# A change to a kernel

A Trainium2 kernel in raw Bass. Each change is traced through the code before it is run; then its result is given, and at the end why.

## The inputs

From the reference program:

~~~python
D_MODEL = 1024
BATCH = 1
SEQ = 256
DEPTH = 2
N_CONV_LAYERS = DEPTH // 2
N_MLA_LAYERS = DEPTH - N_CONV_LAYERS
CONV_WIDTH = 3
V_HEAD_DIM = 128
N_HEADS = D_MODEL // V_HEAD_DIM
QK_NOPE_DIM = 128
QK_ROPE_DIM = 64
KV_LORA_RANK = D_MODEL // 4
Q_LORA_RANK = 3 * D_MODEL // 8
D_FF = -(-8 * D_MODEL // (3 * 256)) * 256
ROPE_THETA = 10000.0
RMS_EPS = 1e-6
Q_BLOCK = 128
DEPTH_2 = 1
EPS = 1e-6
GRID_W = 64
D_MIX = D_MODEL
GLA_HEADS = 4
GLA_DK = 64
GLA_DV = 128
GLA_KEY_WIDTH = GLA_HEADS * GLA_DK
GLA_WIDTH = GLA_HEADS * GLA_DV
GLA_GATE_RANK = 16
GLA_GATE_NORM = 16.0
GLA_CHUNK = 64
ATT_HEADS = 8
ATT_KV_HEADS = 2
ATT_HEAD_DIM = 64
ATT_WIDTH = ATT_HEADS * ATT_HEAD_DIM
ATT_KV_WIDTH = ATT_KV_HEADS * ATT_HEAD_DIM
N_GROUPS = 8
EXPERTS_PER_GROUP = 8
N_EXPERTS = N_GROUPS * EXPERTS_PER_GROUP
TOP_K = 2
D_EXPERT = 512
MOE_BLOCK = 128
D_IN = 2336
_drawn_inputs = setup_inputs
def setup_inputs(seed=0):
    out = dict(first_inputs(seed))
    for name, value in second_inputs(seed + 1).items():
        if name != "x":
            out[name + "_2"] = value
    return out
def setup_inputs(seed=0):
    import zlib
    import numpy as np
    out = dict(_drawn_inputs(seed))
    spreads = {}
    factors = {'conv_ffn_norm_g': 3.571,
     'kv_norm_g': 6.471,
     'kv_latent_norm_g': 5.748,
     'mla_norm_g': 8.0,
     'mla_q_norm_g': 8.0,
     'mla_ffn_norm_g': 3.34,
     'gla_up_fwd_bias_2': 3.766,
     'gla_up_bwd_bias_2': 4.036,
     'gla_out_gain_2': 4.461,
     'q_norm_gain_2': 3.543,
     'k_norm_gain_2': 4.444,
     'att_out_gain_2': 4.831,
     'norm2_gain_2': 2.947,
     'b_group_2': 8.0,
     'b_expert_2': 7.219,
     'final_gain_2': 2.826}
    for name, (base, spread) in spreads.items():
        noise = np.random.default_rng([zlib.crc32(name.encode()), seed]).standard_normal(out[name].shape)
        drawn = base * np.exp(spread * noise) if base else spread * noise
        out[name] = __import__('jax').numpy.asarray(drawn.astype(out[name].dtype))
    for name, factor in factors.items():
        out[name] = (out[name] * factor).astype(out[name].dtype)
    return out
~~~

## The kernel

This version passes the check below. Parts that the changes do not touch are left out, as marked.

~~~python
import concourse.bass as bass
from concourse import mybir
import numpy as np
F32 = mybir.dt.float32
F32R = mybir.dt.float32r
I32 = mybir.dt.int32
U32 = mybir.dt.uint32
ALU = mybir.AluOpType
ACT = mybir.ActivationFunctionType
AX = mybir.AxisListType.X
P = 128
T = 256
TT = T // P
D = 1024
KD = D // P
EPS = 1e-6
DFF = 2816
JC = D // 256
# ... lines 19 to 22 left out
VD = 128
QR = 384
KVR = 256
GH, DK, DV, CH = 4, 64, 128, 64
NCH = T // CH
AH, AKV, AD = 8, 2, 64
# ... lines 29 to 34 left out
UNIT = 2048
RAW = 6
SPLIT = 3
# ... lines 38 to 40 left out
RING_AT = KEPT_AT + 2 * UNIT * 4
# ... lines 42 to 44 left out
N_FFN = 3 * JF
# ... lines 46 to 48 left out
U_WIN = U_FFN2 + N_FFN
N_WIN = 10
U_WOUT = U_WIN + N_WIN
U_MOE = U_WOUT + 4
ROWS = {}
# ... lines 54 to 69 left out
def shape_constants():
    c = np.zeros((P, NCONST), np.float32)
    def put(name, a):
        at, n = CONST[name]
# ... lines 74 to 86 left out
    for tt in range(TT):
        t = tt * P + p
        row, col = (t // 64).astype(np.float32), (t % 64).astype(np.float32)
        ang = np.concatenate([row[:, None] * inv, col[:, None] * inv], axis=1).astype(np.float32)
        at = CONST["ax_cos"][0] + 32 * tt
        c[:, at:at + 32] = np.cos(ang)
        at = CONST["ax_sin"][0] + 32 * tt
# ... lines 94 to 98 left out
def program(nc, a, consts_d, out):
    sems, chained = {}, {}
    def s(name):
        name = chained.get(name, name)
        if name not in sems:
            sems[name] = nc.alloc_semaphore(name)
        return sems[name]
    stages = {}
    for kind, runs in (
            ("acc", [(t, 2) for t in ("cv", "ffn1", "mla", "ffn2", "mix")]),
            ("ssq", [("cv", 2), ("ffn1", 2), ("mla", 2), ("latq", 1), ("latkv", 1), ("ffn2", 2), ("end1", 2), ("n1", 2), ("g", 1), ("a", 1),
                     ("n2", 2), ("end", 2)]),
            ("mean", [("cv", 2), ("ffn1", 1), ("mla", 1), ("latq", 1), ("latkv", 1), ("ffn2", 1), ("end1", 1), ("n1", 1), ("qkn", 1), ("g", 1),
                      ("a", 1), ("n2", 1), ("end", 2)]),
            ("rstd", [("cv", 2), ("ffn1", 1), ("mla", 1), ("latq", 1), ("latkv", 1), ("ffn2", 1), ("end1", 1), ("n1", 1), ("qkn", 1), ("g", 1),
# ... lines 114 to 123 stand in the diff
            stages[f"{tag}_{kind}"] = (f"all_{kind}", base)
            base += n
    for sem, runs in (
# ... lines 127 to 129 left out
        base = 0
        for tag, n in runs:
            stages[tag], chained[tag] = (sem, base), sem
            base += n
    def mark(name, n):
        sem, base = stages.get(name, (name, 0))
        return s(sem), base + n
# ... lines 137 to 141 left out
    raw = ring[:, 0:RAW, :]
    w_split = nc.alloc_sbuf_tensor_at("w_split", [P, SPLIT, 2, UNIT], F32R, offset=RING_AT + RAW * UNIT * 4)
# ... lines 144 to 148 left out
    at = nc.lookup_mloc(x_slots).addr
    xT_hi, xT_lo, xS_hi, xS_lo = (nc.alloc_sbuf_tensor_at(name, [P, KD, T], F32R, offset=at + 4 * UNIT * q)
# ... lines 151 to 157 left out
    ps = nc.alloc_psum_tensor("ps", [P, 8, 512], F32)
    def const(name):
        at, n = CONST[name]
        return cst[:, at:at + n]
    ident = const("ident")
    def col(name, i=0):
        return pcol[:, ROWS[name] + i:ROWS[name] + i + 1]
# ... lines 165 to 167 left out
    def bank(b, n=512, at=0):
        return ps[:, b, at:at + n]
    def num(u, i=None):
        return u if i is None else i * RAW + u
    def load(sp, u, unit, i=None):
        src, n = unit
        if u >= RAW:
            sp.wait_ge(s("raw_read"), num(u - RAW + 1, i))
        sp.dma_start(raw[:, u % RAW, 0:n], src).then_inc(s(f"raw_full{u % RAW}"), 16)
    def split_hi(act, u, n, i=None):
        rev = u // RAW + 1
        act.wait_ge(s(f"raw_full{u % RAW}"), 16 * rev if i is None else i * 16 + 16 * rev)
        if u >= SPLIT:
            act.wait_ge(s("used"), num(u - SPLIT + 1, i))
        act.activation(w_split[:, u % SPLIT, 0, 0:n], raw[:, u % RAW, 0:n], ACT.Copy).then_inc(s("hi_done"), 1)
    def split_lo(dve, u, n, i=None):
# ... lines 184 to 189 stand in the diff
        v = u % SPLIT
        return (w_split[:, v, 0, 0:k * c].rearrange("p (k c) -> p k c", k=k),
                w_split[:, v, 1, 0:k * c].rearrange("p (k c) -> p k c", k=k))
    def passes(pe, out_ap, stat_hi, stat_lo, mov_hi, mov_lo, first, last):
        pe.matmul(out_ap, stat_hi, mov_hi, start=first, stop=False, skip_group_check=True)
        pe.matmul(out_ap, stat_hi, mov_lo, start=False, stop=False, skip_group_check=True)
        return pe.matmul(out_ap, stat_lo, mov_hi, start=False, stop=last, skip_group_check=True)
    def keep_busy(pe, n, b):
        for _ in range(n):
            pe.matmul(bank(b), zeros[:, :], zeros[:, None, :].broadcast_to([P, 4, P]), start=True, stop=True, skip_group_check=True)
    def by_channel(pe, u, out_bank, x, i=None, ready=None):
        unit_ready(pe, u, i)
# ... lines 202 to 220 stand in the diff
                if between is not None and (tt, part) in ((0, 1), (1, 0)):
                    last.then_inc(s("all_acc"), 1)
                    if tt:
                        between()
        return last
    xT = (xT_hi, xT_lo)
    xS = (xS_hi, xS_lo)
    ACC = [[bank(4), bank(5)], [bank(6), bank(7)]]
    def clear_acc(pe, prev=None):
        if prev is not None:
            pe.wait_ge(*mark(f"{prev}_h", 3))
        for tt in range(TT):
# ... lines 233 to 246 left out
    size = [0] * U_MOE
# ... lines 248 to 251 left out
        size[u] = UNIT
# ... lines 253 to 255 left out
        size[u] = UNIT
# ... lines 257 to 262 left out
    def ahead_lo(dve, u):
        split_lo(dve, u + SPLIT, size[u + SPLIT])
# ... lines 265 to 284 left out
        for tt in range(TT):
# ... lines 286 to 289 left out
        pool.tensor_tensor(small[:, 4 + tt:5 + tt], small[:, 2 + tt:3 + tt], const("half")[:, 0:1], ALU.pow).then_inc(s("all_rstd"), 1)
    def norm_pool(pool, tag):
        for tt in range(TT):
# ... lines 293 to 300 left out
        for tt in range(TT):
# ... lines 302 to 304 left out
        for tt in range(TT):
# ... lines 306 to 310 left out
    def turn_rows(pe, prev, tag, tt, ks):
        pe.wait_ge(*mark(f"{prev}_h", 1 if tt == 0 else 2 + ks[0] // 4))
# ... lines 313 to 316 left out
    def first_rows(pe, prev, tag):
        return lambda: turn_rows(pe, prev, tag, 0, range(KD))
    def other_rows(pe, prev, tag):
        for ks in (range(4), range(4, KD)):
            turn_rows(pe, prev, tag, 1, ks)
# ... lines 322 to 329 stand in the diff
            else:
                dve.wait_ge(s("used"), units_done)
            src = ps[:, 4 + 2 * tt + at // 512:4 + 2 * tt + (at + n) // 512, :].rearrange("p b n -> p (b n)")
            dve.tensor_tensor(h[:, tt, at:at + n], h[:, tt, at:at + n], src, ALU.add).then_inc(s("all_h"), 1)
    def both_rstd_dve(dve, tag):
        dve.wait_ge(*mark(f"{tag}_ssq", 2))
        dve.tensor_scalar(small[:, 2:4], small[:, 0:2], 1.0 / D, EPS, ALU.mult, ALU.add).then_inc(s("all_mean"), 1)
        dve.wait_ge(*mark(f"{tag}_rstd", 1))
    def both_rstd_pool(pool, tag, at=4):
        pool.wait_ge(*mark(f"{tag}_mean", 1))
        pool.tensor_tensor(small[:, at:at + 2], small[:, 2:4], const("half")[:, 0:1].broadcast_to([P, 2]), ALU.pow).then_inc(s("all_rstd"), 1)
# ... lines 341 to 343 left out
        for tt in range(TT):
# ... lines 345 to 348 left out
        for tt in range(TT):
# ... lines 350 to 354 left out
    def rb2(n):
        return rb[:, None, :].broadcast_to([P, n, T])
# ... lines 357 to 376 stand in the diff
    OTHER_ROWS = [("ffn1_norm", "conv_ffn_norm_g"), ("kv_norm", "kv_norm_g"),
                  ("mla_norm", "mla_norm_g"), ("ffn2_norm", "mla_ffn_norm_g"), ("norm1", "norm1_gain_2"),
                  ("kv_latent", "kv_latent_norm_g"), ("q_norm", "mla_q_norm_g"),
# ... lines 380 to 383 left out
    def parameter_columns(pe, part, b):
# ... lines 385 to 389 left out
        pe.transpose(bank(b, n), work[0:n, ROW_AT + P * part:ROW_AT + P * part + P], ident[0:n, 0:n]).then_inc(s("pcol_T"), 1)
# ... lines 391 to 420 left out
    def conv_out(pe, j, u):
        pe.wait_ge(s("cv_alo"), j + 1)
        last = by_token(pe, u, ACC, (aT_hi[:, j % 2], aT_lo[:, j % 2]), [0, 1], 2, D, 512, False, j == JC - 1,
                        between=first_rows(pe, "cv", "ffn1") if j == JC - 1 else None)
# ... lines 425 to 457 left out
    def conv_dve(dve):
# ... lines 459 to 467 left out
        for j in range(JC):
# ... lines 469 to 492 left out
            dve.wait_ge(s("used"), u + 3)
# ... lines 494 to 498 left out
            if j == ROWS_AT:
# ... lines 500 to 502 left out
                gain = pcol[:, ROWS["norm1"]:ROWS["norm1"] + KD]
                dve.tensor_tensor(gain, gain, pcol[:, ROWS["final_norm"]:ROWS["final_norm"] + KD], ALU.mult).then_inc(s("norm1_gain"), 1)
            if j == JC - 1:
                a_lo()
# ... lines 507 to 513 stand in the diff
    FG = 4096
    def ffn_pe(pe, n, base):
        t = f"ffn{n}"
        prev, after = (("cv", "mla"), ("mla", "n1"))[n - 1]
        other_rows(pe, prev, t)
        def up(u, parity, i=None, ready=None):
# ... lines 520 to 526 left out
        def down(u, slot_j, jj, i=None, last_block=False):
            pe.wait_ge(s(f"{t}_alo"), jj)
            last = by_token(pe, u, ACC, (aT_hi[:, slot_j], aT_lo[:, slot_j]), [0, 1], 2, D, 512, False, last_block, i=i,
                            between=first_rows(pe, t, after) if last_block else None)
            last.then_inc(s("used"), 1)
        up(base, 0, ready=f"{t}x_lo")
# ... lines 533 to 537 left out
    def ffn_act(act, n, base, prev, gain):
# ... lines 539 to 543 left out
        def gate(jj):
            act.wait_ge(s(f"{t}_g"), jj)
            act.activation(wk(FG, 512), wk(FG + 1024, 512), ACT.Silu).then_inc(s(f"{t}_silu"), 1)
        def a_hi(slot_j, jj, used, i=None):
            act.wait_ge(s(f"{t}_a"), jj)
            if used is not None:
                act.wait_ge(s("used"), num(used, i))
# ... lines 551 to 553 left out
        ahead_hi(act, base + 1)
        gate(1)
        a_hi(0, 1, None)
        with act.Fori(0, (JF - 1) // 2) as i:
# ... lines 558 to 570 stand in the diff
        ahead_lo(dve, base - 1)
        rstd_rows_out(dve, t, RB_BANK)
# ... lines 573 to 583 stand in the diff
                dve.wait_ge(s(f"{t}_alo"), jj0)
            dve.tensor_tensor(two(wk(FG + 512, 512)), two(bank(2 * parity + 1)), rb2(2), ALU.mult).then_inc(s(f"{t}_u"), 1)
            dve.wait_ge(s(f"{t}_u"), jj)
            dve.wait_ge(s(f"{t}_silu"), jj)
            dve.tensor_tensor(wk(FG + 512, 512), wk(FG + 512, 512), wk(FG, 512), ALU.mult).then_inc(s(f"{t}_a"), 1)
        def a_lo(slot_j, jj):
            dve.wait_ge(s(f"{t}_ahi"), jj)
            dve.tensor_tensor(aT_lo[:, slot_j].rearrange("p f t -> p (f t)"), wk(FG + 512, 512),
# ... lines 592 to 608 stand in the diff
                                     small[:, first:first + count], 1.0 / width, EPS, ALU.mult, ALU.add)
        last.then_inc(s("all_mean"), 1)
        dve.wait_ge(*mark(f"{tag}_rstd", 1))
    def rstd_pool(pool, tag, at, n):
        pool.wait_ge(*mark(f"{tag}_mean", 1))
        pool.tensor_tensor(small[:, at + n:at + 2 * n], small[:, at:at + n],
                           const("half")[:, 0:1].broadcast_to([P, n]), ALU.pow).then_inc(s("all_rstd"), 1)
# ... lines 616 to 619 left out
    SM, PB, PT = 11648, 12416, 13184
# ... lines 621 to 629 left out
        for tt in range(TT):
# ... lines 631 to 646 left out
    def halves_rope(dve, x, dst, tt, groups):
# ... lines 648 to 656 left out
        dve_step(dve, dve.tensor_tensor(dst[:, :, 32:64], t[2], t[3], ALU.add))
    def mla_pe(pe):
        u = U_MLA
        other_rows(pe, "ffn1", "mla")
# ... lines 661 to 684 stand in the diff
                    m = [w[:, k, :].rearrange("p (h c) -> p h c", c=192)[:, :, NOPE:192] for w in (hi, lo)]
# ... lines 686 to 704 stand in the diff
            pe.wait_ge(s("qpe"), half + 1)
            for c in range(2):
                for tt in range(TT):
                    last = pe.transpose(bank(b, P, c * T + tt * P), wk(QPE + 512 * tt + 256 * half + c * P, P), ident)
            last.then_inc(s("qpe_T"), 1)
        def head(t):
            if t < HEADS:
                r = slice(64 * (t % 2), 64 * (t % 2) + 64)
                if t >= 2:
                    pe.wait_ge(s("sc_read"), t - 1)
                for tt in range(TT):
                    o = bank(t % 2, P * (tt + 1), P * tt)
                    qs = slice(T * t + P * tt, T * t + P * tt + P)
                    n = P * (tt + 1)
                    pe.matmul(o, work[:, QN + qs.start:QN + qs.stop], wk(KN + T * t, n), start=True, stop=False, skip_group_check=True)
                    last = pe.matmul(o, work[r, QPT + T * (t // 2) + P * tt:QPT + T * (t // 2) + P * tt + P],
                                     work[r, KPT:KPT + n], start=False, stop=True, skip_group_check=True)
                last.then_inc(s("scores"), 1)
            if 1 <= t <= HEADS:
                v = t - 1
                pe.wait_ge(s("probs"), v + 1)
                if v:
                    pe.wait_ge(s("pt_read"), v)
                for q in range(3):
                    last = pe.transpose(bank(2, P, q * P), wk(PB + 384 * (v % 2) + q * P, P), ident)
                last.then_inc(s("probs_T"), 1)
            if t >= 2:
                v = t - 2
                pe.wait_ge(s("pt_read"), v + 1)
                if v:
                    pe.wait_ge(s("at_lo"), v)
                o = T * (v % 2)
                pt = wk(PT + 384 * (v % 2), 384)
# ... lines 738 to 749 stand in the diff
        for c in range(2):
            for tt in range(TT):
                last = pe.transpose(bank(2, P, c * T + tt * P), wk(CL + 256 * tt + c * P, P), ident)
        last.then_inc(s("lat_T"), 1)
# ... lines 754 to 787 stand in the diff
        squares_act(act, "ffn1", "mla", 0)
        operand_act(act, "mlaq", "mla_T", NORM_BANKS, lambda k: col("mla_norm", k), xS)
        squares_act(act, "ffn1", "mla", 1)
        ahead_hi(act, u - 1)
        operand_act(act, "mlax", "mla_T", NORM_BANKS, lambda k: col("kv_norm", k), xT, also="mlaq_lo")
        def latent_squares(units, b, n, at):
            act.wait_ge(s("used"), units)
            act.wait_ge(*mark("mla_rstd", 1))
            for tt in range(TT):
                last = act.activation(wk(2048 + 512 * tt, n), bank(b + tt, n), ACT.Square, scale=small[:, 4 + tt:5 + tt], accum_out=small[:, at + tt:at + tt + 1])
            last.then_inc(s("all_ssq"), 1)
# ... lines 799 to 806 stand in the diff
        ahead_hi(act, u + 3)
# ... lines 808 to 815 stand in the diff
            act.activation(wk(QPT + 512 * half, 512), bank(b), ACT.Copy).then_inc(s("qpt"), 1)
        def head(t):
            if t < HEADS:
                m = 32 + 8 * (t % 2)
                act.wait_ge(s("smax"), t + 1)
                if t >= 2:
                    act.wait_ge(s("probs_T"), t - 1)
                for tt, (c0, n) in enumerate(((0, P), (P, T))):
                    last = act.activation(wk(PB + 384 * (t % 2) + c0, n), wk(SM + 384 * (t % 2) + c0, n), ACT.Exp,
                                          bias=small[:, m + 2 + tt:m + 3 + tt], scale=SCALE, accum_out=small[:, m + 4 + tt:m + 5 + tt])
                last.then_inc(s("exps"), 1)
            if 1 <= t <= HEADS:
                v = t - 1
                act.wait_ge(s("probs_T"), v + 1)
                if v >= 2:
                    act.wait_ge(s("att"), v - 1)
                act.activation(wk(PT + 384 * (v % 2), 384), bank(2, 384), ACT.Copy).then_inc(s("pt_read"), 1)
            if t >= 2:
                v = t - 2
                act.wait_ge(s("att"), v + 1)
# ... lines 836 to 860 stand in the diff
        head(9)
        for q in range(1, 3):
# ... lines 863 to 869 stand in the diff
        both_rstd_dve(dve, "mla")
        ahead_lo(dve, u)
        dve.wait_ge(*mark("latq_ssq", 1))
        rstd_dve(dve, "latq", [(8, 2, QR)], 12, 2)
        for tt in range(TT):
            last = dve.tensor_scalar(wk(CQ + QR * tt, QR), bank(4 + tt, QR), small[:, 14 + tt:15 + tt], small[:, 4 + tt:5 + tt],
# ... lines 876 to 883 stand in the diff
            dve.tensor_scalar(wk(CL + 256 * tt, 256), bank(6 + tt, KVR), small[:, 18 + tt:19 + tt], small[:, 4 + tt:5 + tt],
                              ALU.mult, ALU.mult)
# ... lines 886 to 888 left out
        for tt in range(TT):
# ... lines 890 to 892 left out
        last.then_inc(s("latents"), 1)
        def rotate(half, b):
# ... lines 895 to 897 left out
            dve.sem_inc(s("qpe"), 1)
        def values_read(unit, q):
            dve.wait_ge(s("used"), unit + 1)
            dve.tensor_copy(wk(VV, 2048).rearrange("p (t n) -> p t n", t=2)[:, :, 512 * q:512 * q + 512], ps[:, 6:8, :])\
                .then_inc(s("v_read"), 1)
        def head(t):
            if t < HEADS:
                m = 32 + 8 * (t % 2)
                sm = wk(SM + 384 * (t % 2), 384)
                dve.wait_ge(s("scores"), t + 1)
                if t >= 2:
                    dve.wait_ge(s("exps"), t - 1)
                dve.tensor_tensor(sm, bank(t % 2, 384), const("causal"), ALU.add).then_inc(s("sc_read"), 1)
                dve.wait_ge(s("sc_read"), t + 1)
                dve.tensor_reduce(small[:, m:m + 1], sm[:, 0:P], AX, ALU.max)
                dve_step(dve, dve.tensor_reduce(small[:, m + 1:m + 2], sm[:, P:384], AX, ALU.max))
                dve.tensor_scalar(small[:, m + 2:m + 4], small[:, m:m + 2], -SCALE, None, ALU.mult).then_inc(s("smax"), 1)
                dve.wait_ge(s("exps"), t + 1)
                dve_step(dve, dve.reciprocal(small[:, m + 6:m + 8], small[:, m + 4:m + 6]))
                pb = wk(PB + 384 * (t % 2), 384)
                dve.tensor_scalar(pb[:, 0:P], pb[:, 0:P], small[:, m + 6:m + 7], None, ALU.mult)
                dve.tensor_scalar(pb[:, P:384], pb[:, P:384], small[:, m + 7:m + 8], None, ALU.mult).then_inc(s("probs"), 1)
            if t >= 2:
                v = t - 2
                dve.wait_ge(s("at_hi"), v + 1)
                dve.tensor_tensor(xT_lo[:, v, :], bank(3, T, T * (v % 2)), xT_hi[:, v, :].bitcast(F32), ALU.subtract)\
# ... lines 924 to 944 stand in the diff
            head(t)
# ... lines 946 to 957 stand in the diff
        dve.tensor_scalar(small[:, 2:4], small[:, 0:2], 1.0 / D, EPS, ALU.mult, ALU.add).then_inc(s("all_mean"), 1)
        for tt in range(TT):
            dve.tensor_tensor(h[:, tt, :], h[:, tt, :], wk(GROW, D), ALU.mult).then_inc(s("gained"), 1)
# ... lines 961 to 964 left out
        dve.tensor_scalar(small[:, 22:24], small[:, 20:22], 1.0 / D, EPS, ALU.mult, ALU.add).then_inc(s("all_mean"), 1)
        for tt in range(TT):
# ... lines 967 to 970 left out
    def end1_act(act):
# ... lines 972 to 975 left out
        for tt in range(TT):
            act.wait_ge(s("gained"), tt + 1)
            act.activation(wk(D * tt, D), h[:, tt, :], ACT.Square, accum_out=small[:, 6 + tt:7 + tt]).then_inc(s("all_ssq"), 1)
# ... lines 979 to 981 left out
        pool.tensor_tensor(small[:, 24:26], small[:, 22:24], const("half")[:, 0:1].broadcast_to([P, 2]), ALU.pow).then_inc(s("all_rstd"), 1)
    GQ, GK, GV, SG, ZT, QK, AV = 2048, 2560, 3072, 4096, 5120, 5632, 6912
    A = [0, 1024] + [7168 + 1024 * q for q in range(7)]
# ... lines 985 to 990 left out
    def chunks(q, d):
# ... lines 992 to 994 left out
    def win_pe(pe):
# ... lines 996 to 999 left out
        def halves(unit, b, q):
            outs = [[bank(b + tt, 256, 256 * q)] for tt in range(TT)]
# ... lines 1002 to 1006 left out
        hi, lo = weights(u + 3, KD, 160)
# ... lines 1008 to 1031 left out
        for tt in range(TT):
# ... lines 1033 to 1036 left out
    def gla_scores_pe(pe):
        pe.wait_ge(*mark("qe_ke", 1))
        pe.wait_ge(*mark("sg_read", 1))
        for d in range(2):
            for n in range(NCH):
                for r in range(2):
                    for par in range(2):
# ... lines 1044 to 1046 left out
                        half = slice(64 * (n % 2), 64 * (n % 2) + 64)
# ... lines 1048 to 1076 left out
        for tt in range(TT):
# ... lines 1078 to 1082 left out
    def gla_past_pe(pe):
        for n in range(NCH):
            half = slice(64 * (n % 2), 64 * (n % 2) + 64)
# ... lines 1086 to 1105 left out
    def win_act(act):
# ... lines 1107 to 1111 left out
        for tt in range(TT):
            for r in range(2):
                dst = wk(QK + 640 * tt, 512).rearrange("p (i r c) -> p i r c", r=2, c=AD)[:, :, r, :]
# ... lines 1115 to 1127 left out
        act_step(act, act.activation(blk(5), blk(3), ACT.Exp, scale=-1.0))
# ... lines 1129 to 1132 left out
        for tt in range(TT):
# ... lines 1134 to 1142 left out
        act.activation(blk(6), blk(2), ACT.Exp, scale=-1.0).then_inc(s("e"), 1)
# ... lines 1144 to 1147 left out
        for tt in range(TT):
# ... lines 1149 to 1155 left out
        for at, first, n in parts:
# ... lines 1157 to 1159 left out
        for at, first, n in parts:
# ... lines 1161 to 1186 left out
        for tt in range(TT):
# ... lines 1188 to 1192 left out
        for tt in range(TT):
# ... lines 1194 to 1263 left out
    def gla_masked_dve(dve):
        dve.wait_ge(s("mask_room"), 1)
        dve.wait_ge(*mark("gscores", 1))
        for d in range(2):
            for half in range(2):
# ... lines 1269 to 1271 left out
                for par in range(2):
                    dst = work[rows, A[(3, 7)[d]]:A[(3, 7)[d]] + 1024].rearrange("p (g c) -> p g c", c=2 * P)[:, :, par * P + 64 * half:par * P + 64 * half + 64]
# ... lines 1274 to 1276 left out
    def gla_states_dve(dve):
# ... lines 1278 to 1281 left out
        for q in range(3):
            for d in range(2):
                n = q + 1 if d == 0 else 2 - q
                m = n - 1 if d == 0 else n + 1
                for r in range(2):
                    dst = wk(A[(5, 8)[d]] + 256 * (n - 1 if d == 0 else n) + DV * r, DV)
                    if q == 0:
                        last = dve.tensor_copy(dst, added(d, m, r))
                    else:
                        prev = wk(A[(5, 8)[d]] + 256 * (m - 1 if d == 0 else m) + DV * r, DV)
# ... lines 1292 to 1299 left out
        for tt in range(TT):
# ... lines 1301 to 1311 left out
    def gqa_pe(pe):
# ... lines 1313 to 1353 left out
            if t == 7:
                gla_out_pe(pe)
# ... lines 1356 to 1362 stand in the diff
        for c in range(4):
            for tt in range(TT):
                last = pe.transpose(bank(ON_BANK + c // 2, P, (c % 2) * T + P * tt), xw(ON + 512 * tt + P * c, P), ident)
# ... lines 1366 to 1372 stand in the diff
        for t in range(AH + 1):
            if t < AH:
# ... lines 1375 to 1383 left out
            if t >= 1:
# ... lines 1385 to 1388 left out
                act.activation(xw(PT2 + 512 * (v % 2), 512), bank(P_BANK), ACT.Copy).then_inc(s("apt_read"), 1)
            if t == 1:
                act.wait_ge(*mark("kl_T", 1))
                act.activation(blk(6), ps[:, 4:6, :].rearrange("p b n -> p (b n)"), ACT.Copy).then_inc(s("klt"), 1)
# ... lines 1393 to 1405 left out
        for tt in range(TT):
# ... lines 1407 to 1450 left out
        for tt in range(TT):
# ... lines 1452 to 1467 left out
        for tt in range(TT):
# ... lines 1469 to 1493 left out
        for tt in range(TT):
# ... lines 1495 to 1498 left out
        for tt in range(TT):
            m = 40 * tt
            act.activation(small[:, m + 31:m + 32], small[:, m + 30:m + 31], ACT.Exp).then_inc(s("vexp"), 1)
    def router_dve(dve):
# ... lines 1503 to 1513 left out
        tiles = range(TT)
# ... lines 1515 to 1548 left out
    def by_tile(at, n=1):
# ... lines 1550 to 1558 left out
        for tt in range(TT):
            last = dve.tensor_scalar(wk(GATE + NE * tt, NE), wk(ONE + 128 * tt, NE), by_tile(36)[:, tt, :], None, ALU.mult)
        dve_step(dve, last)
        for tt in range(TT):
# ... lines 1563 to 1615 left out
        at = RAW + 2 * ((U_WOUT + 1 + k - 6) % SPLIT)
# ... lines 1617 to 1816 left out
        def column(at, e, tt, n=1):
# ... lines 1818 to 1871 left out
        for tt in range(TT):
# ... lines 1873 to 1876 left out
        for tt in range(TT):
# ... lines 1878 to 1891 left out
    with nc.Block() as block:
        def load_rows(eng, names):
            for name, src in names:
                v = a[src]
                v = v.rearrange({1: "(k p) -> k p", 2: "a (k p) -> (a k) p", 3: "a b (k p) -> (a b k) p"}[len(v.shape)], p=P)
                first = names is FIRST_ROWS
# ... lines 1898 to 2054 left out
~~~

## The check

Each version is built for the chip and then run in the instruction-level simulator with its race detector on. The run must end, and the outputs must be finite and agree with the reference within bounds. A version can fail by a data race, a semaphore race, a deadlock, NaN or inf, wrong values, a read of memory that it has not written, or a refusal by the build. The simulator fills memory that was never written with NaN and refuses most reads of bytes that still belong to an earlier tile. The race detector takes semaphore waits and drains, with what follows from them, as order. Queue order serves between TensorE's matmuls and transposes, except in the row-tile case below; on another engine it does not order a compute instruction's write after an earlier compute instruction's read, whatever the distance. It also counts as data races, when nothing orders them, two engines on one PSUM bank and 32-partition quadrant, reads included; two matmuls from different row tiles of one tiling mode into one bank and quadrant; and two Pool instructions in which different Q7 cores both read or both write the same 16 partitions, the cores being counted from each operand's start partition. A wait on an engine's compute instruction covers its earlier compute instructions. Most reads of SBUF or PSUM bytes last written under another tensor's name are refused, padding included.

## Change 1, to the kernel above

~~~diff
--- before.py
+++ after.py
@@ -114,10 +114,10 @@
                       ("a", 1), ("n2", 1), ("end", 2)]),
             ("xn", [("cv", 2)]),
             ("T", [("cv", 4), ("ffn1", 4), ("mla", 4), ("ffn2", 4), ("n1", 4), ("n2", 4)]),
-            ("hi", [("cvx", 4), ("ffn1x", 4), ("mlaq", 4), ("mlax", 4), ("cq", 2), ("cl", 1), ("ffn2x", 4), ("n1x", 4), ("og", 2),
-                    ("mo", 2)]),
-            ("lo", [("cvx", 4), ("ffn1x", 4), ("mlaq", 4), ("mlax", 4), ("cq", 2), ("cl", 1), ("ffn2x", 4), ("n1x", 4), ("og", 2),
-                    ("mo", 2)]),
+            ("hi", [("cvx", 8), ("ffn1x", 8), ("mlaq", 8), ("mlax", 8), ("cq", 3), ("cl", 2), ("ffn2x", 8), ("n1x", 8), ("og", 4),
+                    ("mo", 4)]),
+            ("lo", [("cvx", 8), ("ffn1x", 8), ("mlaq", 8), ("mlax", 8), ("cq", 3), ("cl", 2), ("ffn2x", 8), ("n1x", 8), ("og", 4),
+                    ("mo", 4)]),
             ("h", [("cv", 3), ("ffn1", 3), ("mla", 3), ("ffn2", 3), ("mix", 3)])):
         base = 0
         for tag, n in runs:
@@ -184,6 +184,11 @@
         dve.wait_ge(s("hi_done"), num(u + 1, i))
         dve.tensor_tensor(w_split[:, u % SPLIT, 1, 0:n], raw[:, u % RAW, 0:n],
                           w_split[:, u % SPLIT, 0, 0:n].bitcast(F32), ALU.subtract).then_inc(s("raw_read"), 1)
+    def lo_half(dve, u, half):
+        n = size[u] // 2
+        at = slice(n * half, n * half + n)
+        dve.wait_ge(s("hi_done"), u + 1)
+        return dve.tensor_tensor(w_split[:, u % SPLIT, 1, at], raw[:, u % RAW, at], w_split[:, u % SPLIT, 0, at].bitcast(F32), ALU.subtract)
     def unit_ready(pe, u, i=None):
         pe.wait_ge(s("raw_read"), num(u + 1, i))
     def weights(u, k, c):
@@ -202,19 +207,19 @@
         hi, lo = weights(u, KD, 256)
         for f in range(2):
             for k in range(KD):
-                if ready is not None and f == 0 and k % 2 == 0:
-                    pe.wait_ge(*mark(ready, k // 2 + 1))
+                if ready is not None and f == 0:
+                    pe.wait_ge(*mark(ready, k + 1))
                 last = passes(pe, bank(out_bank, T, f * T), hi[:, k, f * P:(f + 1) * P], lo[:, k, f * P:(f + 1) * P],
                               x[0][:, k, :], x[1][:, k, :], k == 0, k == KD - 1)
         last.then_inc(s("used"), 1)
-    def by_token(pe, u, outs, x, chunks, k, c, n, first, last_unit, cols=None, i=None, between=None, ready=None):
+    def by_token(pe, u, outs, x, chunks, k, c, n, first, last_unit, cols=None, i=None, between=None, ready=None, tiles=range(TT)):
         unit_ready(pe, u, i)
         hi, lo = weights(u, k, c)
-        for tt in range(TT):
+        for tt in tiles:
             for part in range(len(outs[tt])):
                 for q, ch in enumerate(chunks):
-                    if ready is not None and tt == 0 and part == 0 and q % 2 == 0:
-                        pe.wait_ge(*mark(ready, ch // 2 + 1))
+                    if ready is not None and tt == 0 and part == 0:
+                        pe.wait_ge(*mark(ready, ch + 1))
                     cs = slice(part * n, part * n + n) if cols is None else cols
                     last = passes(pe, outs[tt][part], x[0][:, ch, tt * P:(tt + 1) * P], x[1][:, ch, tt * P:(tt + 1) * P],
                                   hi[:, q, cs], lo[:, q, cs], first and q == 0, last_unit and q == len(chunks) - 1)
@@ -322,8 +327,12 @@
     def squares_act(act, prev, tag, tt):
         act.wait_ge(*mark(f"{prev}_h", (1, 3)[tt]))
         square(act, tag, tt, tt)
-    def add_sums(dve, units_done, prev):
+    def add_sums(dve, units_done, prev, split=None):
         for q in range(3):
+            if split is not None and q % 2 == 0:
+                last = lo_half(dve, split, q // 2)
+                if q:
+                    last.then_inc(s("raw_read"), 1)
             tt, at, n = ((0, 0, D), (1, 0, 512), (1, 512, 512))[q]
             if q < 2:
                 dve.wait_ge(*mark(f"{prev}_acc", q + 1))
@@ -357,20 +366,18 @@
     def operand_act(act, tag, psum_tag, banks, gain, dst, first=0, at=0, also=None):
         for b, (pb, n) in enumerate(banks):
             act.wait_ge(*mark(psum_tag, at + b + 1))
-            if also is not None:
-                act.wait_ge(*mark(also, b + 1))
             for q in range(n):
                 k = first + 2 * b + q
-                last = act.activation(dst[0][:, k, :], bank(pb, T, q * T), ACT.Copy, scale=gain(2 * b + q))
-            last.then_inc(s("all_hi"), 1)
+                if also is not None:
+                    act.wait_ge(*mark(also, 2 * b + q + 1))
+                act.activation(dst[0][:, k, :], bank(pb, T, q * T), ACT.Copy, scale=gain(2 * b + q)).then_inc(s("all_hi"), 1)
     def operand_dve(dve, tag, banks, gain, dst, first=0):
         for b, (pb, n) in enumerate(banks):
-            dve.wait_ge(*mark(f"{tag}_hi", b + 1))
             for q in range(n):
                 k = first + 2 * b + q
-                last = dve.scalar_tensor_tensor(dst[1][:, k, :], bank(pb, T, q * T), gain(2 * b + q),
-                                                dst[0][:, k, :].bitcast(F32), ALU.mult, ALU.subtract)
-            last.then_inc(s("all_lo"), 1)
+                dve.wait_ge(*mark(f"{tag}_hi", 2 * b + q + 1))
+                dve.scalar_tensor_tensor(dst[1][:, k, :], bank(pb, T, q * T), gain(2 * b + q),
+                                         dst[0][:, k, :].bitcast(F32), ALU.mult, ALU.subtract).then_inc(s("all_lo"), 1)
     NORM_BANKS = [(0, 2), (1, 2), (2, 2), (3, 2)]
     ROW_AT = 7168
     FIRST_ROWS = [("conv_norm", "conv_norm_g"), ("conv_w", "conv_w")]
@@ -507,7 +514,7 @@
             ahead_lo(dve, u + 2)
             if j < JC - 1:
                 a_lo()
-            if j:
+            if 0 < j < JC - 1:
                 ahead_lo(dve, u + 3)
             if j == ROWS_AT:
                 rope_tables_dve(dve)
@@ -558,13 +565,13 @@
             for q in range(2):
                 u = base + 2 + 3 * q
                 split_hi(act, u + SPLIT, UNIT, i)
-                split_hi(act, u + SPLIT + 1, UNIT, i)
                 gate(i * 2 + (2 + q))
                 a_hi((1 + q) % 2, i * 2 + (2 + q), u, i)
+                split_hi(act, u + SPLIT + 1, UNIT, i)
                 split_hi(act, u + SPLIT + 2, size[u + SPLIT + 2], i)
     def ffn_dve(dve, n, base, gain, prev):
         t = f"ffn{n}"
-        add_sums(dve, base, prev)
+        add_sums(dve, base, prev, base + 1)
         operand_dve(dve, f"{t}x", NORM_BANKS, gain, xT)
         both_rstd_dve(dve, t)
         rstd_rows_dve(dve, t, 4)
@@ -573,11 +580,12 @@
         dve.wait_ge(s("rb"), rb_turns[t])
         def two(v):
             return v.rearrange("p (f t) -> p f t", f=2)
-        def gated(u, parity, jj, jj0, i=None):
+        def gate(u, parity, jj0, i=None):
             dve.wait_ge(s("used"), num(u + 1, i))
             if jj0 is not None:
                 dve.wait_ge(s(f"{t}_silu"), jj0)
             dve.tensor_tensor(two(wk(FG + 1024, 512)), two(bank(2 * parity)), rb2(2), ALU.mult).then_inc(s(f"{t}_g"), 1)
+        def gated(u, parity, jj, jj0, i=None):
             dve.wait_ge(s("used"), num(u + 2, i))
             if jj0 is not None:
                 dve.wait_ge(s(f"{t}_ahi"), jj0)
@@ -592,17 +600,18 @@
                               aT_hi[:, slot_j].rearrange("p f t -> p (f t)").bitcast(F32), ALU.subtract)\
                 .then_inc(s(f"{t}_alo"), 1)
         ahead_lo(dve, base)
-        ahead_lo(dve, base + 1)
+        gate(base, 0, None)
         gated(base, 0, 1, None)
         a_lo(0, 1)
         with dve.Fori(0, (JF - 1) // 2) as i:
             for q in range(2):
                 u = base + 2 + 3 * q
+                split_lo(dve, u + SPLIT - 1, UNIT, i)
+                gate(u, (1 + q) % 2, i * 2 + (1 + q), i)
                 split_lo(dve, u + SPLIT, UNIT, i)
-                split_lo(dve, u + SPLIT + 1, UNIT, i)
                 gated(u, (1 + q) % 2, i * 2 + (2 + q), i * 2 + (1 + q), i)
                 a_lo((1 + q) % 2, i * 2 + (2 + q))
-                split_lo(dve, u + SPLIT + 2, size[u + SPLIT + 2], i)
+                split_lo(dve, u + SPLIT + 1, UNIT, i)
     def rstd_dve(dve, tag, groups, at, n):
         for first, count, width in groups:
             last = dve.tensor_scalar(small[:, at + first - groups[0][0]:at + first - groups[0][0] + count],
@@ -661,24 +670,29 @@
         for q in range(2):
             by_token(pe, u + q, [[bank(4, QR)], [bank(5, QR)]], xS, range(4 * q, 4 * q + 4), 4, QR, QR,
                      q == 0, q == 1, ready="mlaq_lo").then_inc(s("used"), 1)
-        for q in range(2):
+        def latents(q):
             by_token(pe, u + 2 + q, [[bank(6, 320)], [bank(7, 320)]], xT, range(4 * q, 4 * q + 4), 4, 320, 320,
                      q == 0, q == 1, ready="mlax_lo").then_inc(s("used"), 1)
+        latents(0)
         pe.wait_ge(s("latents"), 1)
         for c in range(3):
             for tt in range(TT):
                 last = pe.transpose(bank(2 + c // 2, P, (c % 2) * T + tt * P), wk(CQ + QR * tt + c * P, P), ident)
             if c:
                 last.then_inc(s("lat_T"), 1)
-        def queries(unit, q, b, rot_bank, room=None):
+        latents(1)
+        def queries(unit, q, b, rot_bank):
+            plain_queries(unit, b)
+            rotary_queries(unit, q, rot_bank)
+        def plain_queries(unit, b):
             unit_ready(pe, unit)
             hi, lo = weights(unit, 3, 384)
             for hh in range(2):
                 for k in range(3):
                     cs = slice(192 * hh, 192 * hh + NOPE)
                     passes(pe, bank(b, T, hh * T), hi[:, k, cs], lo[:, k, cs], xS_hi[:, k, :], xS_lo[:, k, :], k == 0, k == 2)
-            if room is not None:
-                pe.wait_ge(*room)
+        def rotary_queries(unit, q, rot_bank):
+            hi, lo = weights(unit, 3, 384)
             for tt in range(TT):
                 for k in range(3):
                     ts = slice(tt * P, tt * P + P)
@@ -686,19 +700,22 @@
                     last = passes(pe, bank(rot_bank, P, T * tt + P * (q % 2)).rearrange("p (h c) -> p h c", c=ROPE), xS_hi[:, k, ts], xS_lo[:, k, ts],
                                   m[0], m[1], k == 0, k == 2)
             last.then_inc(s("used"), 1)
-        def keys_values(unit, b, room):
+        def keys(unit, b):
             unit_ready(pe, unit)
             hi, lo = weights(unit, 2, 1024)
             for hh in range(4):
                 for k in range(2):
                     cs = slice(256 * hh, 256 * hh + NOPE)
-                    passes(pe, bank(b + hh // 2, T, (hh % 2) * T), hi[:, k, cs], lo[:, k, cs], xT_hi[:, k, :], xT_lo[:, k, :], k == 0, k == 1)
-            pe.wait_ge(*room)
+                    last = passes(pe, bank(b + hh // 2, T, (hh % 2) * T), hi[:, k, cs], lo[:, k, cs], xT_hi[:, 6 + k, :], xT_lo[:, 6 + k, :],
+                                  k == 0, k == 1)
+            last.then_inc(s("keys"), 1)
+        def values(unit):
+            hi, lo = weights(unit, 2, 1024)
             for tt in range(TT):
                 for k in range(2):
                     ts = slice(tt * P, tt * P + P)
                     m = [w[:, k, :].rearrange("p (h c) -> p h c", c=256)[:, :, NOPE:256] for w in (hi, lo)]
-                    last = passes(pe, bank(6 + tt).rearrange("p (h c) -> p h c", c=VD), xT_hi[:, k, ts], xT_lo[:, k, ts],
+                    last = passes(pe, bank(6 + tt).rearrange("p (h c) -> p h c", c=VD), xT_hi[:, 6 + k, ts], xT_lo[:, 6 + k, ts],
                                   m[0], m[1], k == 0, k == 1)
             last.then_inc(s("used"), 1)
         def rotated(half, b):
@@ -738,12 +755,13 @@
                 pe.matmul(bank(3, T, o), wk(VV + VD * v, VD), pt[:, 0:T], start=True, stop=False, skip_group_check=True)
                 pe.matmul(bank(3, P, o + P), wk(VV + 1024 + VD * v, VD), pt[:, T:384], start=False, stop=True, skip_group_check=True)\
                     .then_inc(s("att"), 1)
-        def out_unit(q):
+        def out_unit(q, tiles=range(TT)):
             pe.wait_ge(s("at_lo"), 2 * q + 2)
-            by_token(pe, u + 10 + q, ACC, xT, [2 * q, 2 * q + 1], 2, D, 512, q == 0, q == 3,
-                     between=first_rows(pe, "mla", "ffn2") if q == 3 else None)\
-                .then_inc(s("used"), 1)
-        pe.wait_ge(*mark("cq_lo", 2))
+            last = by_token(pe, u + 10 + q, ACC, xT, [2 * q, 2 * q + 1], 2, D, 512, q == 0, q == 3,
+                            between=first_rows(pe, "mla", "ffn2") if q == 3 else None, tiles=tiles)
+            if tiles[-1] == TT - 1:
+                last.then_inc(s("used"), 1)
+        pe.wait_ge(*mark("cq_lo", 3))
         queries(u + 4, 0, 0, 4)
         queries(u + 5, 1, 1, 4)
         pe.wait_ge(s("latents"), 2)
@@ -754,34 +772,35 @@
         for tt in range(TT):
             last = pe.transpose(bank(3, P, tt * P), wk(KPE + P * tt, P), ident)
         last.then_inc(s("lat_T"), 1)
-        pe.wait_ge(*mark("cl_lo", 1))
+        plain_queries(u + 7, 5)
+        pe.wait_ge(*mark("cl_lo", 2))
         pe.wait_ge(s("kpt"), 1)
-        keys_values(u + 6, 2, (s("latents"), 2))
-        queries(u + 7, 2, 5, 6, (s("v_read"), 1))
+        keys(u + 6, 2)
+        values(u + 6)
         pe.wait_ge(s("qn_read"), 2)
         rotated(0, 0)
+        pe.wait_ge(s("v_read"), 1)
+        rotary_queries(u + 7, 2, 6)
         pe.wait_ge(s("kn_read"), 1)
         pe.wait_ge(s("qpt"), 1)
         head(0)
-        queries(u + 8, 3, 4, 6)
+        plain_queries(u + 8, 4)
         head(1)
+        rotary_queries(u + 8, 3, 6)
+        head(2)
         pe.wait_ge(s("qn_read"), 4)
-        keys_values(u + 9, 4, (s("qpe"), 2))
-        head(2)
+        keys(u + 9, 4)
+        head(3)
         pe.wait_ge(s("kn_read"), 2)
         rotated(1, 4)
-        head(3)
+        values(u + 9)
         pe.wait_ge(s("qpt"), 2)
-        pe.wait_ge(s("v_read"), 2)
-        head(4)
-        head(5)
-        out_unit(0)
-        head(6)
-        head(7)
-        out_unit(1)
-        head(8)
-        head(9)
-        out_unit(2)
+        for q in range(3):
+            for tt in range(TT):
+                if q == 1 and tt == 0:
+                    pe.wait_ge(s("v_read"), 2)
+                head(4 + 2 * q + tt)
+                out_unit(q, [tt])
         out_unit(3)
     def mla_act(act):
         u = U_MLA
@@ -799,8 +818,8 @@
         ahead_hi(act, u)
         latent_squares(u + 2, 4, QR, 8)
         ahead_hi(act, u + 1)
+        operand_act(act, "cq", "lat_T", [(2, 2), (3, 1)], lambda k: col("q_norm", k), xS)
         ahead_hi(act, u + 2)
-        operand_act(act, "cq", "lat_T", [(2, 2), (3, 1)], lambda k: col("q_norm", k), xS)
         act.wait_ge(*mark("latq_ssq", 1))
         latent_squares(u + 4, 6, KVR, 10)
         act.wait_ge(*mark("latkv_ssq", 1))
@@ -808,8 +827,8 @@
         def queries_read(unit, q, b):
             act.wait_ge(s("used"), unit + 1)
             act.activation(wk(QN + 512 * q, 512), bank(b), ACT.Copy).then_inc(s("qn_read"), 1)
-        def keys_read(unit, q, b):
-            act.wait_ge(s("used"), unit + 1)
+        def keys_read(q, b):
+            act.wait_ge(s("keys"), q + 1)
             act.activation(wk(KN + 1024 * q, 1024), ps[:, b:b + 2, :].rearrange("p b n -> p (b n)"), ACT.Copy).then_inc(s("kn_read"), 1)
         def rotated_read(half, b):
             act.wait_ge(s("qpe_T"), half + 1)
@@ -836,25 +855,26 @@
                 act.activation(xT_hi[:, v, :], bank(3, T, T * (v % 2)), ACT.Copy).then_inc(s("at_hi"), 1)
         ahead_hi(act, u + 4)
         queries_read(u + 4, 0, 0)
-        operand_act(act, "cl", "lat_T", [(2, 2)], lambda k: col("kv_latent", k), xT, at=2)
+        operand_act(act, "cl", "lat_T", [(2, 2)], lambda k: col("kv_latent", k), xT, first=6, at=2)
         act.wait_ge(s("lat_T"), 4)
         act.activation(wk(KPT, T), bank(3, T), ACT.Copy).then_inc(s("kpt"), 1)
         queries_read(u + 5, 1, 1)
         ahead_hi(act, u + 5)
-        keys_read(u + 6, 0, 2)
+        keys_read(0, 2)
+        rotated_read(0, 0)
         ahead_hi(act, u + 6)
-        rotated_read(0, 0)
         queries_read(u + 7, 2, 5)
         ahead_hi(act, u + 7)
         head(0)
+        head(1)
         queries_read(u + 8, 3, 4)
         ahead_hi(act, u + 8)
-        head(1)
-        keys_read(u + 9, 1, 4)
         head(2)
+        keys_read(1, 4)
+        head(3)
         rotated_read(1, 4)
         ahead_hi(act, u + 9)
-        for t in range(3, 8):
+        for t in range(4, 8):
             head(t)
         ahead_hi(act, u + 10)
         head(8)
@@ -863,7 +883,7 @@
             ahead_hi(act, u + 10 + q)
     def mla_dve(dve):
         u = U_MLA
-        add_sums(dve, u, "ffn1")
+        add_sums(dve, u, "ffn1", u + 1)
         operand_dve(dve, "mlaq", NORM_BANKS, lambda k: col("mla_norm", k), xS)
         ahead_lo(dve, u - 1)
         operand_dve(dve, "mlax", NORM_BANKS, lambda k: col("kv_norm", k), xT)
@@ -876,8 +896,8 @@
                                      ALU.mult, ALU.mult)
         last.then_inc(s("latents"), 1)
         ahead_lo(dve, u + 1)
+        operand_dve(dve, "cq", [(2, 2), (3, 1)], lambda k: col("q_norm", k), xS)
         ahead_lo(dve, u + 2)
-        operand_dve(dve, "cq", [(2, 2), (3, 1)], lambda k: col("q_norm", k), xS)
         dve.wait_ge(*mark("latkv_ssq", 1))
         rstd_dve(dve, "latkv", [(10, 2, KVR)], 16, 2)
         for tt in range(TT):
@@ -924,21 +944,21 @@
                     .then_inc(s("at_lo"), 1)
         ahead_lo(dve, u + 3)
         ahead_lo(dve, u + 4)
+        operand_dve(dve, "cl", [(2, 2)], lambda k: col("kv_latent", k), xT, first=6)
         dve.wait_ge(s("used"), u + 6)
         rotate(0, 4)
-        operand_dve(dve, "cl", [(2, 2)], lambda k: col("kv_latent", k), xT)
         ahead_lo(dve, u + 5)
         values_read(u + 6, 0)
         ahead_lo(dve, u + 6)
         head(0)
+        ahead_lo(dve, u + 7)
+        head(1)
         dve.wait_ge(s("used"), u + 9)
         rotate(1, 6)
-        ahead_lo(dve, u + 7)
-        head(1)
-        values_read(u + 9, 1)
         head(2)
         ahead_lo(dve, u + 8)
         head(3)
+        values_read(u + 9, 1)
         head(4)
         ahead_lo(dve, u + 9)
         for t in range(5, 8):
@@ -946,12 +966,11 @@
         ahead_lo(dve, u + 10)
         head(8)
         head(9)
-        for q in range(1, 3):
-            ahead_lo(dve, u + 10 + q)
+        ahead_lo(dve, u + 11)
     GROW = 9216
     SCALES = 26
     def end1_dve(dve):
-        add_sums(dve, U_WIN, "ffn2")
+        add_sums(dve, U_WIN, "ffn2", U_WIN + 1)
         operand_dve(dve, "n1x", NORM_BANKS, lambda k: col("norm1", k), xT)
         dve.wait_ge(s("grow"), 16)
         dve.wait_ge(*mark("end1_ssq", 2))
@@ -1356,7 +1375,7 @@
         def w_out(q):
             by_token(pe, U_WOUT + q, ACC, xT, [2 * q, 2 * q + 1], 2, D, 512, q == 0, q == 3,
                      between=first_rows(pe, "mix", "n2") if q == 3 else None).then_inc(s("used"), 1)
-        pe.wait_ge(*mark("og_lo", 2))
+        pe.wait_ge(*mark("og_lo", 4))
         pe.wait_ge(*mark("past_read", 1))
         w_out(0)
         pe.wait_ge(s("on"), 1)
@@ -1366,7 +1385,7 @@
             if c % 2:
                 last.then_inc(s("on_T"), 1)
         w_out(1)
-        pe.wait_ge(*mark("mo_lo", 2))
+        pe.wait_ge(*mark("mo_lo", 4))
         w_out(2)
         w_out(3)
     def gqa_act(act):
~~~

### Trace

1. Hunks in order.
   - Stage table: `hi`/`lo` counts rise per tag (`cvx` 4→8, `cq` 2→3, `cl` 1→2, `og`, `mo` 2→4).
   - `lo_half`: half of a `w_split` lo slot, no increment of its own.
   - `by_channel`/`by_token`: wait per chunk (`k + 1`, `ch + 1`); new `tiles`.
   - `add_sums`: splits a unit's lo in two halves, `raw_read` on the second.
   - `operand_act`/`operand_dve`: wait and increment per chunk, not per bank.
   - `conv_dve`: last `ahead_lo(dve, u + 3)` dropped.
   - `ffn_act`/`ffn_dve`: splits reordered; `gate` separated from `gated`.
   - MLA: PE, ACT and DVE orders changed; `keys` semaphore; cl operand moved to chunks 6 and 7; `out_unit` per tile.
   - `end1_dve`, `gqa_pe`: split argument and new wait counts.

2. Stage counts. `NORM_BANKS` gives four banks times two chunks, eight increments per tag. For cq, `[(2, 2), (3, 1)]` gives 3; for cl, `[(2, 2)]` gives 2. All equal the new table. Consumers shown wait `cq_lo` 3, `cl_lo` 2, `og_lo` 4, `mo_lo` 4. The producers of og and mo are left out.

3. Does PE start a chunk too early? `by_channel` waits `k + 1`, and DVE increments `all_lo` after chunk k. Chunk 0 needs 1, chunk 4 needs 5, chunk 7 needs 8. The DVE increment follows its wait on hi, so both operands are there.

4. Missing lo split in conv? The last trip skips `ahead_lo(dve, u + 3)`. The next split in FFN is `ahead_lo(dve, base - 1)`, unit base+2, so the one skipped must be base+1 for the passing order. `add_sums(dve, base, prev, base + 1)` supplies it. `lo_half` waits `hi_done` for u+1 units; ACT wrote that hi only after `used` freed the slot. The `raw_read` on the second half covers the first. Count and order agree.

5. FFN loop with JF = 11, five trips of two. First: u = base+2, splits base+4, base+5, base+6; units base+2 and base+3 came before. Next q: base+7, 8, 9. Last: u = base+29, splits base+31, 32, 33. Then `add_sums` in MLA or end1 does the following unit, base+34, and continues as before.

6. Can ACT and DVE deadlock there? DVE needs hi of u+2 at a turn's start. ACT made it at the end of its previous turn, waiting `used` u, that is unit u-1, whose `alo` is already done. DVE then needs hi of u+3, which ACT makes before `gate`. ACT puts hi u+4 after `a_hi`, and DVE takes lo u+4 after `a_lo`. Each wait points backwards. `gate` overwrites FG+1024 only after silu jj0. No cycle.

7. MLA tail: `ahead_lo(dve, u + 11)` makes u+14, the first FFN2 unit, and FFN2's `add_sums` makes u+15. ACT makes hi of u+15 after out unit u+12, whose inputs are ready by head(9). The chain holds.

8. Operand pair, PSUM side. ACT for bank b now runs:
   `act.activation(dst[0][:, k, :], bank(pb, T, q * T), ACT.Copy, ...).then_inc(s("all_hi"), 1)`
   for q = 0 and q = 1. DVE runs `dve.wait_ge(*mark(f"{tag}_hi", 2 * b + q + 1))` and then reads `bank(pb, T, q * T)`. For b = 0 the operands are ps bank 0, columns 0–255 for q = 0 and 256–511 for q = 1, on all 128 partitions.

9. Is ACT out of bank 0 when DVE enters it? ACT's q = 0 brings hi to 1, which releases DVE's q = 0 read of bank 0. ACT's next instruction is q = 1, also a read of bank 0. With `also` None nothing between them waits on DVE. DVE's wait value 1 does not cover ACT's second read, which would need value 2. So an ACT read and a DVE read of bank 0, same quadrants, stand unordered.

10. Do disjoint columns or read-only access help? The Trainium skill's PSUM page states that ScalarE-read with VectorE-read on one bank and quadrant collides, disjoint columns included, and the check counts reads. In the old form the single increment came after q = 1, so DVE entered bank b only when ACT was past it. The new form removes exactly that order.

11. Middle and last banks: b = 1 gives DVE wait 3 against ACT's chunk 3 in bank 1; b = 3 gives wait 7 against ACT's chunk 7 in bank 3. The same gap repeats. For "mlax", `also="mlaq_lo"` with value `2 * b + q + 1` lets ACT read bank 0 chunk 0 at lo 1 while DVE's mlaq chunk 1 is still a read of bank 0. A second instance. For cq bank 2 and cl bank 2 the pair repeats too.

12. Remaining MLA places. The cl operand writes xT chunks 6, 7, last read by `latents(1)`, which PE issues before the `lat_T` increment that ACT waits for. Keys and values read `6 + k`, matching. `plain_queries(u + 7, 5)` writes bank 5 after `cq_lo` 3, by which time DVE has finished reading its cq latents. `rotary_queries(u + 7, 2, 6)` is behind `v_read` 1. `values(u + 9)` rewrites banks 6 and 7 after `rotated(1, 4)`, whose qpe wait covers DVE's read of bank 6. In `out_unit`, `used` rises only on the tile-1 call, once per unit. These close.

13. Weighing. The weight pipeline and MLA reorder hold on the printed lines. The operand pair does not: from the first layer norm on, ACT's second-chunk read and DVE's first-chunk read of one bank have no order, on every schedule. The numbers may well come out right, as both only read. The expected first report is a PSUM bank race between ACT and DVE in the conv operand stage.

Verdict before the run: it fails with a data race (chance of passing: 4 in 100).

### Result

The version failed with a data race.

~~~text
PsumBankConflict: PSUM bank conflict (core 0): DVE READ(ps) and the earlier Activation READ(ps) both use PSUM bank 0, partitions 0-31, and nothing orders them: the earlier instruction is Activation instruction #7 and engine DVE is only synchronized with Activation instructions through #6.
Prior Instruction I-774 : ACT Activation out=[dt.float32r@xT_hi_50_set+256:[[2048, 128], [1, 256]]] in=[dt.float32@ps_set+256:[[4096, 128], [1, 256]], 0, dt.float32@pcol_set+1:[[102, 128], [1, 1]], 0] func=ActivationFunctionType.Copy  update:S[all_hi]++1
Current Instruction I-2186 : DVE TensorScalarPtr wait:S[all_hi]>=1 out=[dt.float32r@xT_lo_51_set:[[2048, 128], [1, 256]]] in=[dt.float32@ps_set:[[4096, 128], [1, 256]], dt.float32@pcol_set:[[102, 128], [1, 1]], dt.float32@xT_hi_50_set:[[2048, 128], [1, 256]]] op0=AluOpType.mult reverse0=False op1=AluOpType.subtract reverse1=False apply_transpose=False is_tensor_scalar_addr=False is_scalar_tensor_tensor=True is_tensor_tensor_scan=False negate_second_output=False  update:S[all_lo]++1
~~~

## Trying a fix

Step 9 names it: I-774, Activation #7, reads `ps_set+256`, while DVE's I-2186 reads `ps_set` after `all_hi` 1, covering Activation only through #6. Where a wait lets an engine into a bank and quadrant that another engine still reads, as DVE's does here, it should cover all of that engine's reads there. Step 11's `also` and PE's first wait, at likely output bank 0, share the slip.

~~~diff
--- before.py
+++ after.py
@@ -209,5 +209,5 @@
             for k in range(KD):
                 if ready is not None and f == 0:
-                    pe.wait_ge(*mark(ready, k + 1))
+                    pe.wait_ge(*mark(ready, max(k + 1, 2)))
                 last = passes(pe, bank(out_bank, T, f * T), hi[:, k, f * P:(f + 1) * P], lo[:, k, f * P:(f + 1) * P],
                               x[0][:, k, :], x[1][:, k, :], k == 0, k == KD - 1)
@@ -220,5 +220,5 @@
                 for q, ch in enumerate(chunks):
                     if ready is not None and tt == 0 and part == 0:
-                        pe.wait_ge(*mark(ready, ch + 1))
+                        pe.wait_ge(*mark(ready, max(ch + 1, 2)))
                     cs = slice(part * n, part * n + n) if cols is None else cols
                     last = passes(pe, outs[tt][part], x[0][:, ch, tt * P:(tt + 1) * P], x[1][:, ch, tt * P:(tt + 1) * P],
@@ -369,6 +369,6 @@
             for q in range(n):
                 k = first + 2 * b + q
-                if also is not None:
-                    act.wait_ge(*mark(also, 2 * b + q + 1))
+                if also is not None and q == 0:
+                    act.wait_ge(*mark(also, 2 * b + n))
                 act.activation(dst[0][:, k, :], bank(pb, T, q * T), ACT.Copy, scale=gain(2 * b + q)).then_inc(s("all_hi"), 1)
     def operand_dve(dve, tag, banks, gain, dst, first=0):
@@ -376,5 +376,6 @@
             for q in range(n):
                 k = first + 2 * b + q
-                dve.wait_ge(*mark(f"{tag}_hi", 2 * b + q + 1))
+                if q == 0:
+                    dve.wait_ge(*mark(f"{tag}_hi", 2 * b + n))
                 dve.scalar_tensor_tensor(dst[1][:, k, :], bank(pb, T, q * T), gain(2 * b + q),
                                          dst[0][:, k, :].bitcast(F32), ALU.mult, ALU.subtract).then_inc(s("all_lo"), 1)
~~~

Waiting for `2 * b + n` puts DVE behind both ACT reads of a bank, and mlax behind both mlaq reads. Counts stay 8, 3 and 2. PE's first wait of 2 keeps its first matmul off bank 0 until DVE has read both chunks. No added wait points forward. The remaining risk is a second fault in the reordered MLA part or in left-out producers and banks. Chance of passing: 82 in 100.

The patched version passed the check.

The pass confirms that the race over `ps` bank 0 is gone with per-chunk increments kept. The patch is a cure that gives up the ACT and DVE overlap within one bank. It was not run on a chip. No run tested the `also` hunk or PE's waits alone. `up(base, 0, ...)` with DVE's `bank(2 * parity)` supports bank 0 in FFN; the printed `ready` calls of `by_token` write banks 4 to 7, and for those printed calls the `by_token` hunk only adds order.

## Why change 1 failed

The deciding rule is in the check and in the Trainium skill's PSUM page: two engines on one bank and 32-partition quadrant collide, reads and disjoint columns included. Before the change, `last.then_inc(s("all_hi"), 1)` came after both chunks of a bank and DVE waited for `b + 1`, so ACT had left the bank when DVE entered it. One `also` wait per bank gave mlax the same protection.

A chip would be harmed if the reads overlap. That page gives `PSUM_COLLISION`, status 1004, and mostly wrong data for colliding readers, ScalarE against VectorE reads included.

The trace in hindsight. Step 9 decided it. Step 13 is false for a chip in "The numbers may well come out right, as both only read": the Trainium skill says colliding readers mostly get wrong data. The mlax instance in step 11 is a second form of the fault; the patched version waits there for `2 * b + n`. Step 3 asked only whether operands are ready: "Chunk 0 needs 1" leaves PE free to write bank 0 in FFN while DVE may still read its second chunk, which no run reported. The pass with the split halves, the reordered FFN and the MLA reorder kept settles steps 4 to 7 and 12 for the check. Steps 4 and 6 leaned partly on left-out lines of the conv and FFN code.

To carry over. When a handoff between two engines is made finer than a PSUM bank, check whether any instruction of the producer that the wait does not cover, and that nothing else orders, still reads or writes a bank and quadrant that the released engine enters. Disjoint columns and read-only access do not help. Check also whether a third engine, released by the finer count, reads or writes that bank and quadrant while another engine may still access it.
